# A change to a kernel

A Trainium2 kernel in raw Bass. Each change is traced through the code before it is run; then its result is given, and at the end why.

## The inputs

From the reference program:

~~~python
D_MODEL = 1024
BATCH = 1
SEQ = 128
DEPTH = 2
DEC_BATCH = 1
DEC_SEQ = 512
PAST_LEN = 128
GRID_W = 64
RET_HEADS = 4
RET_DK = 128
RET_DV = 256
RET_QK_W = RET_HEADS * RET_DK
RET_V_W = RET_HEADS * RET_DV
RET_CHUNK = 128
NA_HEADS = 8
NA_DH = 64
NA_W = NA_HEADS * NA_DH
NA_WIN_H = 8
NA_WIN_W = 16
Q_BLOCK = 128
D_FF = -(-8 * D_MODEL // (3 * 256)) * 256
ROPE_BASE = 10000.0
EPS = 1e-6
IN_WIDTHS = (RET_QK_W, RET_QK_W, RET_V_W, RET_V_W, NA_W, NA_W, NA_W)
IN_WIDTH = sum(IN_WIDTHS)
kernel_name = 'hybrid_retention_natten_diffusion_step'
_drawn_inputs = setup_inputs
def setup_inputs(seed: int = 0) -> dict:
    key = jax.random.key(seed)
    ks = jax.random.split(key, 24)
    f32 = jnp.float32
    nrm = lambda k, shape, s: jax.random.normal(k, shape, f32) * s
    gamma0 = 1.0 - 2.0 ** (-5.0 - np.arange(RET_HEADS, dtype=np.float32))
    logit0 = jnp.asarray(np.log(gamma0 / (1.0 - gamma0)), f32)
    return {
        'x_prompt': nrm(ks[0], (BATCH, SEQ, D_MODEL), 1.0),
        'x_sample': nrm(ks[1], (DEC_BATCH, DEC_SEQ, D_MODEL), 1.0),
        'cache_na_k': nrm(ks[2], (DEC_BATCH, DEPTH, PAST_LEN, NA_HEADS, NA_DH), 1.0),
        'cache_na_v': nrm(ks[3], (DEC_BATCH, DEPTH, PAST_LEN, NA_HEADS, NA_DH), 1.0),
        'state_ret': nrm(ks[4], (DEC_BATCH, DEPTH, 2, RET_HEADS, RET_DK, RET_DV), 0.5),
        'c': nrm(ks[5], (DEC_BATCH, D_MODEL), 1.0),
        'c_ctx': nrm(ks[6], (D_MODEL,), 1.0),
        'w_ada': nrm(ks[7], (DEPTH, D_MODEL, 6 * D_MODEL), 0.5 * D_MODEL ** -0.5),
        'b_ada': nrm(ks[8], (DEPTH, 6 * D_MODEL), 0.01),
        'norm_pre_mix': 1.0 + nrm(ks[9], (DEPTH, D_MODEL), 0.05),
        'norm_post_mix': 1.0 + nrm(ks[10], (DEPTH, D_MODEL), 0.05),
        'norm_pre_ffn': 1.0 + nrm(ks[11], (DEPTH, D_MODEL), 0.05),
        'norm_post_ffn': 1.0 + nrm(ks[12], (DEPTH, D_MODEL), 0.05),
        'w_in': nrm(ks[13], (DEPTH, D_MODEL, IN_WIDTH), D_MODEL ** -0.5),
        'ret_decay_logit': logit0[None, None, :] + nrm(ks[14], (DEPTH, 2, RET_HEADS), 0.1),
        'ret_gn_gain': 1.0 + nrm(ks[15], (DEPTH, RET_V_W), 0.05),
        'na_rpb': nrm(ks[16], (DEPTH, NA_HEADS, 2 * NA_WIN_H - 1, 2 * NA_WIN_W - 1), 0.02),
        'w_ret_out': nrm(ks[17], (DEPTH, RET_V_W, D_MODEL), RET_V_W ** -0.5),
        'w_na_out': nrm(ks[18], (DEPTH, NA_W, D_MODEL), NA_W ** -0.5),
        'w_gate': nrm(ks[19], (DEPTH, D_MODEL, 2 * D_MODEL), D_MODEL ** -0.5),
        'w_o': nrm(ks[20], (DEPTH, D_MODEL, D_MODEL), D_MODEL ** -0.5),
        'w_ffn_gate': nrm(ks[21], (DEPTH, D_MODEL, D_FF), D_MODEL ** -0.5),
        'w_ffn_up': nrm(ks[22], (DEPTH, D_MODEL, D_FF), D_MODEL ** -0.5),
        'w_ffn_down': nrm(ks[23], (DEPTH, D_FF, D_MODEL), D_FF ** -0.5),
    }
def setup_inputs(seed=0):
    import zlib
    import numpy as np
    out = dict(_drawn_inputs(seed))
    spreads = {}
    factors = {'norm_post_ffn': 2.787, 'na_rpb': 45.981}
    for name, (base, spread) in spreads.items():
        noise = np.random.default_rng([zlib.crc32(name.encode()), seed]).standard_normal(out[name].shape)
        drawn = base * np.exp(spread * noise) if base else spread * noise
        out[name] = __import__('jax').numpy.asarray(drawn.astype(out[name].dtype))
    for name, factor in factors.items():
        out[name] = (out[name] * factor).astype(out[name].dtype)
    return out
~~~

## The kernel

This version passes the check below. Parts that the changes do not touch are left out, as marked.

~~~python
from contextlib import ExitStack
import numpy as np
import concourse.bass as bass
from concourse import mybir
P = 128
D = 1024
KD = D // P
NS, NP_ = 512, 128
T = NS + NP_
HALF = T // 2
DEPTH = 2
RH, DV = 4, 256
NPAIR = 4
GW, GR = 64, 8
WIN = 16
DFF = 2816
FB = DFF // 256
ADA = 6 * KD
SLAB = 1024
RING, MORE = 4, 4
AHEAD = 3
TILES = T // P
CUT = 3 * P
PER_LAYER = 138
SLABS = DEPTH * PER_LAYER
# ... lines 26 to 28 left out
ADA_RING = 4
# ... lines 30 to 33 left out
SEVENS = 2 * (FB - SEVEN)
# ... lines 35 to 47 left out
BLOCKS = [(0, 2, 0), (0, 3, 1), (1, 3, 1), (2, 2, 2)]
# ... lines 49 to 53 left out
STEPS = NPAIR * 5
# ... lines 55 to 60 left out
        self.step, self.count = step, 0
    def add(self, n=1):
        self.count += n * self.step
    def value(self, more=0):
        return self.count + more * self.step
class Units(Tally):
    def __init__(self, eng, tiles, ready, free):
        super().__init__()
        self.eng, self.tiles, self.ready, self.free = eng, tiles, ready, free
    def tile(self, back=0):
        return self.tiles[(self.count - back) % 2]
# ... lines 72 to 77 stand in the diff
    def get(self):
        self.eng.wait_ge(self.ready, self.count + 1)
        return self.tile()
    def release(self, instruction):
        instruction.then_inc(self.free[self.count % 2], 1)
        self.add()
    def wait_released(self, back):
        self.eng.wait_ge(self.free[(self.count - back) % 2], (self.count - back) // 2 + 1)
def build(nc, x_in, w_main, w_first, w_ada, params, decay, state_in, ctx_k, ctx_v, biases, ccol, cvec,
# ... lines 87 to 89 left out
    with ctx:
# ... lines 91 to 103 left out
        hmh = fixed("hmh", [P, KD, T], F32R)
        hml = fixed("hml", [P, KD, T], F32R)
# ... lines 106 to 115 left out
        ident = fixed("ident", [P, P])
        par = fixed("par", [P, DEPTH, NPAR])
        NL = DEPTH * 2 * RH
# ... lines 119 to 122 left out
        mod = fixed("mod", [P, DEPTH, 6 * KD, 2])
        am1 = fixed("am1", [P, DEPTH, KD, 2])
        am2 = fixed("am2", [P, DEPTH, KD, 2])
        gm1 = fixed("gm1", [P, DEPTH, KD, 2])
        gm2 = fixed("gm2", [P, DEPTH, KD, 2])
# ... lines 128 to 153 left out
        qs, ks = qks[:, 0:T], qks[:, T:]
# ... lines 155 to 248 left out
        wsum = [[em(f"e0{n}", [P, 3, 512], F32R) for n in "hl"],
                [em("e1h", [P, 3, 512], F32R), at("e1l", [P, 3, 512], csb_at + 8 * HALF * 4, F32R)]]
        pm = Map(m1.p - Z + SIX % RING * 2 * SLAB * 4)
        c1 = [pm(f"c1{i}", [P, HALF]) for i in range(2)]
        u2, u3, u4 = (pm(n, [P, HALF]) for n in ("u2", "u3", "u4"))
# ... lines 254 to 271 left out
        tr_ready, tr_free, hmh_ready, hm_ready, z_ready, zh_ready, hm0_ready = sems("tr_ready tr_free hmh_ready hm_ready z_ready zh_ready hm0_ready")
# ... lines 273 to 282 left out
        bias_ready, lin_ready, lin_hi, av_half, av_free = sems("bias_ready lin_ready lin_hi av_half av_free")
        lin_free = [sem(f"lin_free{i}") for i in range(2)]
        nsc_ready, s_ready, e_ready, r_ready, d_ready, t_ready = sems("nsc_ready s_ready e_ready r_ready d_ready t_ready")
# ... lines 286 to 301 left out
        def whole(u, to, special):
            if special:
                return [(u[:, 0, 0:CUT], to[:, 0:CUT]), (u[:, 1, 0:T - CUT], to[:, CUT:T])]
            return [(u[:, :, 0:HALF], halves(to))]
# ... lines 306 to 331 left out
        last, uses = [-1] * (RING + MORE), [0] * (RING + MORE)
        for i in range(SLABS):
            j = i % PER_LAYER
            may = (TURNED[i],) if i in TURNED else range(SIX) if j >= 4 + W_O + KD else range(2) if NARROW - 4 <= j < NARROW - 2 or NARROW <= j < WIDE else range(2, RING) if NARROW - 2 <= j < NARROW else range(RING) if j < WIDE else range(RING + MORE)
            s_ = min(may, key=lambda n: (last[n], n < RING))
            uses[s_] += 1
            slot.append(s_); turn_of.append(uses[s_]); prior.append(last[s_])
            last[s_] = i
        PLACES = [sc[0], sc[1], tp[0], tp[1]]
        def place(r, n):
            return PLACES[(7 * r + n) % 4][:, 0:HALF]
# ... lines 343 to 348 left out
        slab_done = []
        FIRST_ADA = DEPTH * ADA - 2 * KD - LAST_ADA
        ada_slot, ada_turn, ada_prior = [], [], []
        last, uses = [-1] * ADA_RING, [0] * ADA_RING
        for i in range(DEPTH * ADA - 2 * KD):
            beside = i < HEADS_ADA[0] if i < FIRST_ADA else i - FIRST_ADA < HEADS_ADA[1]
            s_ = min(range(2, ADA_RING) if beside else range(ADA_RING), key=lambda n: last[n])
            uses[s_] += 1
            ada_slot.append(s_); ada_turn.append(uses[s_]); ada_prior.append(last[s_])
            last[s_] = i
        @block.tensor
# ... lines 360 to 370 stand in the diff
                        wait_chunk(k)
                    a, n, f, z = w(k), HALF, k == 0, k == chunks - 1
# ... lines 373 to 381 stand in the diff
                pe.wait_ge(w_lo[slot[i]], turn_of[i])
                if index is None:
                    slabs.add()
                hi, lo = (t[slot[i]][:, :].rearrange("p (k n) -> p k n", n=cols) for t in (wh, wl))
# ... lines 386 to 394 stand in the diff
                    a = [tokens(m[:, k, :], t) for m in (hmh, hml)]
                    hi, lo = parts[k // 4]
                    mm = product(out, a, (hi[:, k % 4, :], lo[:, k % 4, :]), k == 0, k == KD - 1)
                return mm
            def values(tokens, first=range(4)):
                parts = [slab(256)[1:] for _ in range(2)]
                for tiles in (first, range(4, 5)):
                    u = U.take()
                    for t in tiles:
                        mm = values_of(u[:, t % 4 // 2, t % 2 * 256:t % 2 * 256 + 256], parts, tokens, t)
                    U.give(mm)
# ... lines 406 to 412 stand in the diff
                    pe.wait_ge(tr_free, i - 1)
                if i >= 2:
                    pe.wait_ge(zv_ready, i - 1)
# ... lines 416 to 423 stand in the diff
                if aside:
                    parts = [slab(256, slabs.count + 2 + n)[1:] for n in range(2)]
                for n in range(2):
                    w, _, _ = slab(P)
                    u = U.take()
                    units.append((u, w))
                    U.add()
                    if aside:
# ... lines 432 to 434 left out
                        if n == 1:
                            mm.then_inc(sums_ready, 1)
                            turn_tile()
                    for k in range(KD):
# ... lines 439 to 446 stand in the diff
                    w3, _, _ = slab(P)
                    pe.wait_ge(tr_free, tiles.count - 1)
                    pe.wait_ge(zv_ready, tiles.count - 1)
                    for k in range(KD):
                        product(sc[0][:, 0:CUT], w3(k), [t[:, k, 0:CUT] for t in (hmh, hml)], k == 0, k == KD - 1)
                for n, (u, w) in enumerate(units):
                    for k in range(KD):
                        if n == 0 and k % 4 == 0:
                            pe.wait_ge(hm_ready, (norm + 1) * 2 * TILES - 1 + k // 4)
                        mm = product(u[:, 1, 0:T - CUT], w(k), [t[:, k, CUT:T] for t in (hmh, hml)], k == 0, k == KD - 1)
                    mm.then_inc(unit_ready, 1)
                    slab_done.append((unit_ready, U.count - 1 + n))
                if norm % 2 == 0:
                    for k in range(KD):
                        mm = product(sc[1][:, 0:T - CUT], w3(k), [t[:, k, CUT:T] for t in (hmh, hml)], k == 0, k == KD - 1)
                    mm.then_inc(third_ready, 1)
                    slab_done.append((third_ready, norm // 2 + 1))
# ... lines 464 to 480 left out
            def filled(n):
                for _ in range(n):
                    pe.transpose(tp[1][:, 0:P], ident[:, :], ident[:, :])
            units = []
            def first_step(n, k):
                if k == 0:
                    w, _, _ = slab(P)
                    units.append((U.take(), w))
# ... lines 489 to 491 left out
                for h in range(2):
                    mm = product(u[:, h, 0:HALF], w(k), [t[:, k, h * HALF:(h + 1) * HALF] for t in (hmh, hml)], k == 0, k == KD - 1)
                if k == KD - 1:
                    mm.then_inc(unit_ready, 1)
                    slab_done.append((unit_ready, n + 1))
            pe.wait_ge(cv_load, 32)
            for t in range(TILES):
                turn_tile()
# ... lines 500 to 511 left out
                first_step(0, c - COLUMN_LAG)
                first_sums(c)
                first_step(1, c - COLUMN_LAG)
                turn_rows(c)
            for k in range(KD - COLUMN_LAG, KD):
# ... lines 517 to 539 stand in the diff
                    pe.wait_ge(st_ready, heads.count)
                    for j in range(4):
                        mm = pe.transpose(tp[1][:, j * P:(j + 1) * P], of_tile(ks[:, 0:NS], j), ident[:, :])
                    mm.then_inc(kt_ready, 1)
                    def score_context():
                        pe.wait_ge(yret_ready, heads.count)
                        product(sc[0][:, 0:P], [t[:, NS:T] for t in (kh, kl)], [t[:, NS:T] for t in (qh, ql)], True, True).then_inc(sc_ready, 1)
                    def score(c):
                        if c == 1:
                            pe.wait_ge(p_full, heads.count * 3 + 1)
                        for n in range(2):
                            mm = product(sc[1 - c][:, n * CHUNK:(n + 1) * CHUNK], [of_tile(t[:, 0:NS], 2 * c + n) for t in (kh, kl)],
# ... lines 552 to 555 left out
                    column()
                    score(1)
                    pe.wait_ge(kz_ready, heads.count + 1)
                    for d in range(2):
                        for n in range(2):
                            mm = product(tp[0][:, d * DV:(d + 1) * DV], [t[:, 2 + 2 * d + n, :] for t in (kzh, kzl)],
                                         [t[:, 2 * d + n, :] for t in (vh, vl)], n == 0, n == 1)
                    mm.then_inc(st_psum, 1)
                    column()
                    for d in range(2):
                        mm = product(tp[1][:, d * DV:(d + 1) * DV], (kzh[:, d, :], kzl[:, d, :]),
                                     (vh[:, 4, :], vl[:, 4, :]), True, True)
                    mm.then_inc(st_psum, 1)
                    u = U.take()
                    pe.wait_ge(p_ready, heads.count * 3 + 1)
                    U.give(product(u[:, 0, 0:DV], (ph[:, 2 * NS:], pl[:, 2 * NS:]), (vh[:, 4, :], vl[:, 4, :]), True, True))
                    u = U.take()
                    pe.wait_ge(s0_ready, heads.count * 2 + 2)
                    pe.wait_ge(qd_ready, heads.count + 1)
                    for j in range(4):
# ... lines 576 to 578 left out
                        for n in range(2):
                            at_ = slice(c * NS + n * CHUNK + j % 2 * P, c * NS + n * CHUNK + j % 2 * P + P)
                            product(out, (ph[:, at_], pl[:, at_]), (vh[:, 2 * c + n, :], vl[:, 2 * c + n, :]), n == 0, False)
                        for d in range(2):
                            state = (s0h, s0l) if d == c else (s1h, s1l)
                            mm = product(out, [of_tile(m[:, d, :], j) for m in (qdh, qdl)], [m[:, d, :] for m in state], False, d == 1)
                    U.give(mm)
# ... lines 586 to 594 stand in the diff
                        w, _, _ = slab(P)
                        linear(w, (yrh, yrl), KD,
                               (lambda k: pe.wait_ge(yr_ready, l * KD + k + 1)) if j == 0 and n == 0 else None)
                        slab_over()
                column()
                column()
                for _ in range(2):
                    values(lambda ap, t: ap[:, t * P:(t + 1) * P])
                lin, av = U.tile(), U.tile(1)
                def half_columns():
                    for _ in range(2):
                        w, _, _ = slab(P)
                        for h in range(2):
# ... lines 608 to 621 stand in the diff
                    if p >= 1 and j < 2:
                        pe.wait_ge(lin_free[j], l * 8 + 2 * p)
                    nqh, nql, nkh, nkl = nqk[p % 2]
                    rows = [slice(64 * hh, 64 * hh + 64) for hh in range(2)]
                    terms = ((0, 0), (0, 1), (1, 0))
                    first, tiles, _ = BLOCKS[j]
                    n = tiles * P
                    for t, (a, b) in enumerate(terms):
                        for hh in range(2):
                            pe.matmul(sc[hh][:, 0:n], (nqh, nql)[a][rows[hh], j * P:(j + 1) * P],
                                      (nkh, nkl)[b][rows[hh], first * P:first * P + n], start=t == 0, stop=t == 2)
                    for t, (a, b) in enumerate(terms):
# ... lines 634 to 636 left out
                    mm.then_inc(nsc_ready, 1)
                    if j == 3:
                        for t, (a, b) in enumerate(terms):
                            for hh in range(2):
# ... lines 641 to 647 stand in the diff
                        g = (l * STEPS + i) * 2 + hh
                        pe.wait_ge(d_ready, g + 1)
                        if g >= 2:
                            pe.wait_ge(pt_ready, g - 1)
# ... lines 652 to 658 stand in the diff
                        pe.wait_ge(av_free, (l * NPAIR + p) * 4)
                    if group == 1:
                        pe.wait_ge(av_free, (l * NPAIR + p) * 4 + hh + 1)
                    def vals(t):
# ... lines 663 to 666 left out
                    else:
# ... lines 668 to 670 left out
                        for n in range(2):
                            at_ = slice((n + 1) * P, (n + 2) * P)
                            parts.append((vals(group * 2 + n), to, pth[hh][:, group, :, at_], ptl[hh][:, group, :, at_]))
                    for n, (val, out, hi, lo) in enumerate(parts):
                        pe.matmul(out, val, hi, start=n == 0, stop=False)
                        mm = pe.matmul(out, val, lo, start=False, stop=n == len(parts) - 1)
# ... lines 677 to 679 left out
                for i in range(STEPS + 2):
                    p = min(i // 5, NPAIR - 1)
                    j = i - p * 5
                    if j == 0:
# ... lines 684 to 694 stand in the diff
                            U.wait_released(1)
                        for hh in range(2):
                            weigh(q, group, hh)
                for J in range(2):
                    for n in range(2 if J == 0 else 0, 4):
# ... lines 700 to 704 left out
                        column()
                    for n in range(2):
                        w, _, _ = slab(256)
                        for c in range(2):
                            linear(lambda k: w(k, c * P), (ynh, ynl), NPAIR,
                                   (lambda k: pe.wait_ge(yn_ready, l * NPAIR + k + 1)) if J == 0 and n == 0 and c == 0 else None)
                        slab_over()
                        if J and n == 0:
                            pe.wait_ge(gm_ready, l + 1)
                            for m in range(4):
# ... lines 715 to 721 stand in the diff
                            parts.append(slab(D)[1:])
                            pe.wait_ge(m_ready, l * KD + k + 1)
                        hi, lo = parts[k]
# ... lines 725 to 731 stand in the diff
                    return mm
                units = []
                for t, part in ((0, range(KD - 1)), (1, range(4)), (0, range(KD - 1, KD)), (1, range(4, KD))):
                    if part[0] == 0:
                        units.append(U.take())
                        U.add()
                    mm = mixer_part(units[t], t, part)
                    if part[-1] == KD - 1:
                        mm.then_inc(unit_ready, 1)
                for t in range(2, TILES):
# ... lines 742 to 756 stand in the diff
                    weights = [slab(512)[1:] for _ in range(2)]
                    for t in range(TILES):
                        u = U.take()
                        U.give(down_tile(u, b, t, weights, True, True))
                    slab_over(2)
                    downs.add()
                def seven(r):
# ... lines 764 to 768 left out
                    b11, b21, b22 = ([m[:, k:k + 4, h * HALF:h * HALF + HALF] for m in (hmh, hml)] for k, h in ((0, 0), (4, 0), (4, 1)))
                    t1_, t2_, t3_, t4_ = tsum
                    def quarters(n, w, of):
                        for k in range(4):
                            mm = product(place(r, n), [m[:, k * P:k * P + P] for m in w], [m[:, k, :] for m in of], k == 0, k == 3)
# ... lines 774 to 797 left out
                    slab_done.extend([(seven_done, 7 * (r + 1))] * 2)
                def gate_up(b):
                    if b < SEVEN:
                        for _ in range(4):
                            column()
# ... lines 803 to 806 left out
                column()
                for b in range(1, FB - 1):
                    gate_up(b)
                    down(b - 1)
                gate_up(FB - 1)
                pe.wait_ge(hid_ready, downs.value(1) * 2)
                weights = [slab(512)[1:] for _ in range(2)]
                units = []
                for t in range(2):
                    units.append(U.take())
                    U.add()
                    down_tile(units[t], FB - 2, t, weights, True, False)
                pe.wait_ge(hid_ready, downs.value(2) * 2)
                last_weights = [slab(512)[1:] for _ in range(2)]
                for t in range(2):
                    down_tile(units[t], FB - 1, t, last_weights, False, True).then_inc(unit_ready, 1)
# ... lines 823 to 831 stand in the diff
        def _(sp):
            def weights(i):
                if prior[i] >= 0:
                    sp.wait_ge(*slab_done[prior[i]])
                if i == ASIDE:
                    sp.wait_ge(hid_ready, 2 * FB)
# ... lines 838 to 845 left out
            sp.dma_start(ident[:, :], ident_in).then_inc(cv_load, 16)
            for i, ts in enumerate((slice(0, 1), slice(1, 3), slice(3, TILES))):
                sp.dma_start(x[:, ts, :], x_in[:, ts, :]).then_inc(x_part[i], 16)
            for c in range(KD):
                if c in (2, 3):
                    weights(c - 2)
                sp.dma_start(wf[c][:, :, :], w_first[c]).then_inc(first_in[c], 16)
            for i in range(2, SLABS):
                weights(i)
# ... lines 855 to 859 left out
        def _(g):
# ... lines 861 to 869 left out
            def modulation(n):
                for _ in range(n):
# ... lines 872 to 876 left out
            for l in range(DEPTH):
# ... lines 878 to 895 left out
                for p in range(NPAIR):
                    for kind in range(3):
                        if p:
                            g.wait_ge(s_ready, (l * STEPS + (p - 1) * 5 + (1, 3, 5)[kind]) * 2)
# ... lines 900 to 936 left out
                if l < DEPTH - 1:
                    g.wait_ge(xn_ready, (2 * l + 1) * TILES + 3)
                    constants_of_heads()
            g.wait_ge(st_saved, 16 * DEPTH * RH)
            for i in range(2):
                g.wait_ge(nk_saved[i], 16 * DEPTH * NPAIR // 2)
            g.wait_ge(nv_saved, 16 * DEPTH)
        @block.scalar
        def _(act):
            U = Units(act, unit, unit_ready, unit_free)
            slabs, heads, lins, squares, tiles, hids = (Tally() for _ in range(6))
# ... lines 948 to 961 left out
            def modulated(t, scale, shift):
                i = tiles.count
                n = 1 if t == TILES - 1 else 0
                act.wait_ge(tr_ready, i + 1)
# ... lines 966 to 971 left out
            def modulated_high(t):
                i = tiles.count
                act.wait_ge(tr_free, i + 1)
                act.activation(hmh[:, 0:4, t * P:(t + 1) * P], zs[:, 0:4, :], ACT.Copy).then_inc(hmh_ready, 1)
                act.wait_ge(zv_ready, i + 1)
                act.activation(hmh[:, 4:8, t * P:(t + 1) * P], zs[:, 4:8, :], ACT.Copy).then_inc(hmh_ready, 1)
# ... lines 978 to 984 left out
            def features_first(t):
                act.wait_ge(tr_ready, t + 1)
# ... lines 987 to 994 left out
            def first_high(k):
                act.wait_ge(z_ready, k + 1)
                act.activation(hmh[:, k, :], xt[:, k, :], ACT.Copy).then_inc(zh_ready, 1)
# ... lines 998 to 1020 left out
            for l in range(DEPTH):
# ... lines 1022 to 1177 left out
                lin, av = U.tile(), U.tile(1)
                def half_column(p, h):
                    view = lin[:, lins.count % 2, 0:HALF]
                    act.wait_ge(lin_ready, lins.count + 1)
                    if p == NPAIR - 1:
                        act.activation(gate4[:, h // 2, h % 2 * HALF:(h % 2 + 1) * HALF], view, ACT.Copy).then_inc(lin_free[lins.count % 2], 1)
# ... lines 1184 to 1189 left out
                def turned_high(i, hh):
                    p, j = divmod(i, 5)
                    group, n = (0, 0, 1, 1, 2)[j], width(j)
                    act.wait_ge(t_ready, (l * STEPS + i) * 2 + hh + 1)
# ... lines 1194 to 1197 left out
                for i in range(STEPS + 3):
# ... lines 1199 to 1201 left out
                    if i < STEPS:
                        n = width(j)
                        for hh in range(2):
                            v = j * 2 + hh
                            act.wait_ge(s_ready, (l * STEPS + i) * 2 + hh + 1)
# ... lines 1207 to 1272 left out
                def gate_up(b, more=4):
                    for n in range(2):
# ... lines 1275 to 1280 left out
                        if third:
                            act.activation(sig[:, 0:CUT], sc[0][:, 0:CUT], ACT.Silu)
                            act.activation(sig[:, CUT:T], sc[1][:, 0:T - CUT], ACT.Silu).then_inc(third_free, 1)
# ... lines 1284 to 1360 left out
                for t in range(TILES + 1):
                    if t < TILES:
                        U.add()
                        U.wait_released(1)
                        if l == 0 and t >= 2:
                            act.wait_ge(tr_ready, tiles.count)
# ... lines 1367 to 1380 left out
                    if l == 0 and t < TILES - 1:
                        act.wait_ge(rr_ready, squares.count)
                        act.activation(xs[tiles.count % 2][:, :], x[:, t, :], ACT.Copy, scale=rr2[:, t:t + 1]).then_inc(xs_ready, 1)
        @block.vector
        def _(dve):
            U = Units(dve, unit, unit_ready, unit_free)
            slabs, heads, lins, roots, hids, tiles, tiles_z, his, adas, layer, lows, merges = (Tally() for _ in range(12))
# ... lines 1388 to 1395 left out
            def low_of_merged(c):
                merges.add()
                dve.wait_ge(m_hi, merges.count)
                lo(ml[:, c, :], merged[:, c, :], mh[:, c, :]).then_inc(m_ready, 1)
            def lo(out, full, hi):
# ... lines 1401 to 1417 left out
            def scaled(t):
                inverse(rr2, rt2, t)
                i = tiles.count
                if i >= TILES:
                    dve.wait_ge(tr_ready, i - 1)
# ... lines 1423 to 1425 left out
            def modulated(t, scale, shift):
                i = tiles_z.count
                n = 1 if t == TILES - 1 else 0
                dve.wait_ge(tr_ready, TILES + i + 1)
# ... lines 1430 to 1435 left out
            def modulated_low(t):
                dve.wait_ge(zv_ready, TILES + tiles_z.count + 1)
                for half in (slice(0, 4), slice(4, 8)):
                    lows.add()
                    dve.wait_ge(hmh_ready, lows.count)
                    lo(hml[:, half, t * P:(t + 1) * P], zs[:, half, :], hmh[:, half, t * P:(t + 1) * P]).then_inc(hm_ready, 1)
# ... lines 1442 to 1521 left out
            def features_last(t):
                dve.wait_ge(tr_ready, t + 1)
# ... lines 1524 to 1539 left out
            def first_low(c):
                dve.wait_ge(zh_ready, c + 1)
                lo(hml[:, c, :], xt[:, c, :], hmh[:, c, :]).then_inc(hm0_ready, 1)
# ... lines 1543 to 1566 left out
            for l in range(DEPTH):
                dve.wait_ge(const_in, (l + 1) * CONSTS)
                for h in range(RH):
# ... lines 1570 to 1595 left out
                    lo(chunk_major(qkl[:, QK_PARTS[0]]), by_chunk(qks[:, QK_PARTS[0]]), chunk_major(qkh[:, QK_PARTS[0]])).then_inc(qk_ready, 1)
                    dve.wait_ge(qk_hi, heads.count * 2 + 2)
                    lo(qkl[:, QK_PARTS[1]], qks[:, QK_PARTS[1]], qkh[:, QK_PARTS[1]]).then_inc(qk_ready, 1)
                    if h == 0:
                        split()
                    def decayed():
# ... lines 1602 to 1608 left out
                        lo(qdl[:, 1, :], ksw[:, :], qdh[:, 1, :]).then_inc(qd_ready, 1)
# ... lines 1610 to 1624 left out
                    lo(s0l[:, :, :], s0r[:, :, :], s0h[:, :, :]).then_inc(s0_ready, 1)
# ... lines 1626 to 1635 left out
                    def p_lo(n):
                        w, at_ = (NS, (n - 1) * NS) if n else (P, 2 * NS)
                        dve.wait_ge(p_hi, heads.count * 3 + n + 1)
                        lo(pl[:, at_:at_ + w], pst[:, n % 2, 0:w], ph[:, at_:at_ + w]).then_inc(p_ready, 1)
# ... lines 1640 to 1642 left out
                    lo(kzl[:, :, :], kz[:, :, :], kzh[:, :, :]).then_inc(kz_ready, 1)
# ... lines 1644 to 1659 left out
                    lo(s1l[:, :, :], s0r[:, :, :], s1h[:, :, :]).then_inc(s0_ready, 1)
# ... lines 1661 to 1663 left out
                def low_parts(of):
                    for c in of:
                        dve.wait_ge(yr_hi, l * KD + c + 1)
                        lo(yrl[:, c, :], yret[:, c, :], yrh[:, c, :]).then_inc(yr_ready, 1)
# ... lines 1668 to 1695 left out
                for n in range(2):
# ... lines 1697 to 1707 left out
                    if n == 0:
                        split(2)
                        dve.wait_ge(ctx_hi, 2 * l + 1)
                        lo(cvl, heads_of(cvr[:, :], 4)[:, 0], cvh).then_inc(ctx_ready, 1)
                        dve.wait_ge(ctx_hi, 2 * l + 2)
                        lo(ckl[:, :, :], ckr[:, :, :], ckh[:, :, :]).then_inc(ctx_ready, 1)
                lin, av = U.tile(), U.tile(1)
                dve.drain()
                def half_column(p, h):
                    if p < NPAIR - 1:
                        hi, to = (nqk[(p + 1) % 2][h // 2 * 2 + i][:, h % 2 * HALF:(h % 2 + 1) * HALF] for i in range(2))
                        dve.wait_ge(lin_hi, l * 12 + p * 4 + h + 1)
                        dve.scalar_tensor_tensor(out=to, in0=lin[:, lins.count % 2, 0:HALF], scalar=-Q_SCALE if h < 2 else 1.0,
                                                 in1=f32(hi), op0=ALU.mult, op1=ALU.subtract).then_inc(lin_free[lins.count % 2], 1)
                    lins.add()
                def turned_low(i, hh):
                    j = i % 5
                    group, n = (0, 0, 1, 1, 2)[j], width(j)
                    hi, to = (m[hh][:, group, j % 2, 0:n] for m in (pth, ptl)) if j < 4 else (pch[hh][:, :], pcl[hh][:, :])
                    dve.wait_ge(pt_hi, (l * STEPS + i) * 2 + hh + 1)
                    lo(to, tp[hh][:, 0:n], hi).then_inc(pt_ready, 1)
# ... lines 1729 to 1734 left out
                for i in range(STEPS + 3):
                    p, j = divmod(i, 5)
                    if i < STEPS:
# ... lines 1738 to 1740 left out
                        dve.wait_ge(nsc_ready, l * STEPS + i + 1)
                        for hh in range(2):
                            v, g = j * 2 + hh, (l * STEPS + i) * 2 + hh
                            if g >= 2:
                                dve.wait_ge(t_ready, g - 1)
# ... lines 1746 to 1765 left out
                for c in range(NPAIR):
                    dve.wait_ge(yn_hi, l * NPAIR + c + 1)
                    lo(ynl[:, c, :], yna[:, c, :], ynh[:, c, :]).then_inc(yn_ready, 1)
# ... lines 1769 to 1839 left out
                def low_of_tokens(of):
                    for n in of:
                        dve.wait_ge(ts_hi, 4 * l + (0, 1, 3, 2)[n] + 1)
                        lo(tsum[n][1], whole_sums[n], tsum[n][0]).then_inc(ts_ready, 1)
                def gate_up(b, more=4):
                    for n in range(2):
# ... lines 1846 to 1865 left out
                        lo(hidl[:, b % 2, n, :], sig[:, :], hidh[:, b % 2, n, :]).then_inc(hid_ready, 1)
# ... lines 1867 to 1886 left out
                def pair_low(r, part):
                    i = slabs.count
                    if part < 2:
# ... lines 1890 to 1892 left out
                        lo(wl[j][:, :], raw[j][:, :], wh[j][:, :]).then_inc(w_lo[j], 1)
                    else:
                        dve.wait_ge(ws_hi, l * SEVENS + r + 1)
                        hi, low = wsum[r % 2]
                        lo(low[:, :, :], wwhole[r % 2][:, :, :], hi[:, :, :]).then_inc(ws_ready, 1)
# ... lines 1898 to 1904 left out
                def low_of_hidden(b):
                    for n in range(2):
                        hids.add()
                        dve.wait_ge(hid_hi, hids.count)
                        lo(hidl[:, b % 2, n, :], sigs[n][:, :], hidh[:, b % 2, n, :]).then_inc(hid_ready, 1)
# ... lines 1910 to 1970 left out
                for t in range(TILES + 1):
# ... lines 1972 to 1981 left out
                    if l == 0 and t == TILES:
                        for n in range(2):
                            wait_hi()
                            lo(vl[:, 2 * n, :], U.tile(-n)[:, 1, 256:512], vh[:, 2 * n, :])
# ... lines 1986 to 2060 left out
def kernel(**inputs):
# ... lines 2062 to 2086 left out
    for name in list(arrays):
        arrays[name] = np.ascontiguousarray(arrays[name])
        args.append(nc.dram_tensor(name, arrays[name].shape, mybir.dt.from_np(arrays[name].dtype), kind="ExternalInput").ap())
    args += [nc.dram_tensor(name, shape, F32, kind="ExternalOutput").ap() for name, shape in outs.items()]
    args.append(nc.dram_tensor("x_keep", (P, TILES, D), F32, kind="Internal").ap())
    args.append(nc.dram_tensor("g_rows", (DEPTH, 2, 2, D), F32, kind="Internal").ap())
# ... lines 2093 to 2100 left out
~~~

## The check

Each version is built for the chip and then run in the instruction-level simulator with its race detector on. The run must end, and the outputs must be finite and agree with the reference within bounds. A version can fail by a data race, a semaphore race, a deadlock, NaN or inf, wrong values, a read of memory that it has not written, or a refusal by the build. The simulator fills memory that was never written with NaN and refuses most reads of bytes that still belong to an earlier tile.

## Change 1, to the kernel above

~~~diff
--- before.py
+++ after.py
@@ -72,6 +72,9 @@
     def take(self):
         self.eng.wait_ge(self.free[self.count % 2], self.count // 2)
         return self.tile()
+    def take_next(self):
+        self.eng.wait_ge(self.free[(self.count + 1) % 2], (self.count + 1) // 2)
+        return self.tile(1)
     def give(self, instruction):
         instruction.then_inc(self.ready, 1)
         self.add()
@@ -360,11 +363,20 @@
         def _(pe):
             U = Units(pe, unit, unit_ready, unit_free)
             slabs, heads, lins, downs, tiles = (Tally() for _ in range(5))
-            def product(out, a, b, first, last):
+            def product(out, a, b, first, last, turns=iter(())):
                 pe.matmul(out, a[0], b[0], start=first, stop=False)
+                next(turns, None)
                 pe.matmul(out, a[0], b[1], start=False, stop=False)
-                return pe.matmul(out, a[1], b[0], start=False, stop=last)
-            def linear(w, acts, chunks, wait_chunk=None):
+                next(turns, None)
+                mm = pe.matmul(out, a[1], b[0], start=False, stop=last)
+                next(turns, None)
+                return mm
+            def later(n, turns):
+                for _ in range(n):
+                    yield
+                for mm in turns:
+                    yield mm
+            def linear(w, acts, chunks, wait_chunk=None, turns=iter(())):
                 u = U.take()
                 for k in range(chunks):
                     if wait_chunk:
@@ -373,9 +385,12 @@
                     xs = [[t[:, k, h * n:(h + 1) * n] for t in acts] for h in range(2)]
                     for h in range(2):
                         pe.matmul(u[:, h, 0:n], a[0], xs[h][0], start=f, stop=False)
+                        next(turns, None)
                         pe.matmul(u[:, h, 0:n], a[0], xs[h][1], start=False, stop=False)
+                        next(turns, None)
                     for h in range(2):
                         mm = pe.matmul(u[:, h, 0:n], a[1], xs[h][0], start=False, stop=z)
+                        next(turns, None)
                 U.give(mm)
             def slab(cols, index=None):
                 i = slabs.count if index is None else index
@@ -386,9 +401,9 @@
                 return lambda k, c=0: (hi[:, k, c:c + P], lo[:, k, c:c + P]), hi, lo
             def slab_over(n=1):
                 slab_done.extend([(unit_ready, U.count)] * n)
-            def column(wait_chunk=None):
+            def column(turns=iter(())):
                 w, _, _ = slab(P)
-                linear(w, (hmh, hml), KD, wait_chunk)
+                linear(w, (hmh, hml), KD, turns=turns)
                 slab_over()
             def values_of(out, parts, tokens, t):
                 for k in range(KD):
@@ -406,7 +421,7 @@
                 slab_over(2)
             def head_tokens(ap, j):
                 return of_tile(ap[:, 0:NS], j) if j < 4 else ap[:, NS:T]
-            def turn_tile():
+            def tile_turns():
                 i = tiles.count
                 pe.wait_ge(xs_ready, i + 1)
                 if i >= 2:
@@ -416,8 +431,13 @@
                 of = xu[:, i, :] if i < TILES else xs[i % 2][:, :]
                 for c in range(KD):
                     mm = pe.transpose(banks(i)[c // 4][:, c % 4 * P:(c % 4 + 1) * P], of[:, c * P:(c + 1) * P], ident[:, :])
-                mm.then_inc(tr_ready, 1)
-                tiles.add()
+                    if c == KD - 1:
+                        mm.then_inc(tr_ready, 1)
+                        tiles.add()
+                    yield
+            def turn_tile():
+                for _ in tile_turns():
+                    pass
             def first_columns(norm):
                 units = []
                 aside = norm % 2
@@ -439,8 +459,9 @@
                         if n == 0 and k % 4 == 0:
                             pe.wait_ge(hm_ready, norm * 2 * TILES + 5 + k // 4)
                         if n == 0 and k == 4:
-                            turn_tile()
-                        product(u[:, 0, 0:CUT], w(k), [t[:, k, 0:CUT] for t in (hmh, hml)], k == 0, k == KD - 1)
+                            turns = tile_turns()
+                        product(u[:, 0, 0:CUT], w(k), [t[:, k, 0:CUT] for t in (hmh, hml)], k == 0, k == KD - 1,
+                                turns if n == 0 and k >= 4 else iter(()))
                 if not aside:
                     turn_tile()
                 if norm % 2 == 0:
@@ -517,23 +538,26 @@
                 for n in range(2):
                     first_step(n, k)
             for l in range(DEPTH):
-                def turn_head():
+                def head_turns():
                     pe.wait_ge(yn_scaled, heads.count)
                     pe.wait_ge(p_full, heads.count * 3)
-                    u = U.take()
+                    u = U.take_next()
                     for t in range(TILES):
                         for c in range(2):
                             out = u[:, c, t * P:(t + 1) * P] if t < 4 else sc[0][:, c * P:(c + 1) * P]
-                            mm = pe.transpose(out, y[:, t, c * P:(c + 1) * P], ident[:, :])
-                    U.give(mm)
+                            yield pe.transpose(out, y[:, t, c * P:(c + 1) * P], ident[:, :])
+                def column_and_head():
+                    turns = head_turns()
+                    column(later(6 * KD - 2 * TILES + 1, turns))
+                    for mm in turns:
+                        U.give(mm)
                 for h in range(RH):
                     if h == 0:
                         if l:
                             first_columns(2 * l - 1)
                     else:
                         column()
-                        column()
-                        turn_head()
+                        column_and_head()
                     values(head_tokens, (1, 3) if l and h == 0 else range(4))
                     pe.wait_ge(qk_ready, heads.count * 2 + 2)
                     pe.transpose(tp[0][:, 0:P], ks[:, NS:T], ident[:, :])
@@ -586,9 +610,10 @@
                     heads.add()
                 for j in range(2):
                     column()
-                    column()
                     if j == 0:
-                        turn_head()
+                        column_and_head()
+                    else:
+                        column()
                     column()
                     column()
                     for n in range(4):
@@ -608,14 +633,16 @@
                             bank = lins.count % 2
                             pe.wait_ge(lin_free[bank], lins.count // 2)
                             for k in range(KD):
-                                mm = product(lin[:, bank, 0:HALF], w(k), [t[:, k, h * HALF:(h + 1) * HALF] for t in (hmh, hml)],
-                                             k == 0, k == KD - 1)
-                                if k == KD - 1:
-                                    mm.then_inc(lin_ready, 1)
-                                    lins.add()
-                                    if h == 1:
-                                        slab_done.append((lin_ready, lins.count))
-                                yield
+                                a, b = w(k), [t[:, k, h * HALF:(h + 1) * HALF] for t in (hmh, hml)]
+                                for n, (x, y_) in enumerate(((0, 0), (0, 1), (1, 0))):
+                                    last = k == KD - 1 and n == 2
+                                    mm = pe.matmul(lin[:, bank, 0:HALF], a[x], b[y_], start=k == 0 and n == 0, stop=last)
+                                    if last:
+                                        mm.then_inc(lin_ready, 1)
+                                        lins.add()
+                                        if h == 1:
+                                            slab_done.append((lin_ready, lins.count))
+                                    yield
                 def score(i):
                     p, j = divmod(i, 5)
                     pe.wait_ge(s_ready, (l * STEPS + i) * 2)
@@ -641,7 +668,7 @@
                                 mm = pe.matmul(sc[hh][:, CTX_SCORES], (nqh, nql)[a][rows[hh], NS:T], (nkh, nkl)[b][rows[hh], NS:T],
                                                start=t == 0, stop=t == 2)
                         mm.then_inc(nsc_ready, 1)
-                def turn(i):
+                def turns_of(i):
                     j = i % 5
                     tiles = [BLOCKS[j][0] + n for n in range(BLOCKS[j][1])] + ["ctx"] if j < 4 else [4]
                     for hh in range(2):
@@ -652,7 +679,9 @@
                         for n, t in enumerate(tiles):
                             to = PLACE[j][t] if j < 4 else 0
                             mm = pe.transpose(tp[hh][:, to * P:(to + 1) * P], s[:, hh, n * P:(n + 1) * P], ident[:, :])
-                        mm.then_inc(t_ready, 1)
+                            if n == len(tiles) - 1:
+                                mm.then_inc(t_ready, 1)
+                            yield
                 def weigh(p, group, hh):
                     pe.wait_ge(pt_ready, (l * STEPS + p * 5 + (1, 3, 4)[group]) * 2 + hh + 1)
                     if group == 0:
@@ -684,11 +713,13 @@
                         source, done = half_columns(), 0
                     if i < STEPS and j < 4:
                         score(i)
-                    if 1 <= i <= STEPS:
-                        turn(i - 1)
+                    turns = turns_of(i - 1) if 1 <= i <= STEPS else iter(())
                     due = pieces(p, j)
-                    for _ in range(due - done):
+                    for _ in range(3 * (due - done)):
                         next(source)
+                        next(turns, None)
+                    for _ in turns:
+                        pass
                     done = due
                     for q, group in weighed_at(i):
                         if i == 3:
@@ -715,7 +746,7 @@
                                 mm = pe.transpose(tp[0][0:KD, m * P:(m + 1) * P], (gm1, gm2)[m // 2][:, l, :, m % 2], ident[:, :])
                             mm.then_inc(turned, 1)
                 parts = []
-                def mixer_part(u, t, ks):
+                def mixer_part(u, t, ks, turns=iter(())):
                     cols = slice(t * P, (t + 1) * P)
                     for k in ks:
                         if k == len(parts):
@@ -725,7 +756,7 @@
                         for h in range(2):
                             ns = slice(h * 512, h * 512 + 512)
                             mm = product(u[:, h, :], (mh[:, k, cols], ml[:, k, cols]), (hi[:, 0, ns], lo[:, 0, ns]),
-                                         k == 0, k == KD - 1)
+                                         k == 0, k == KD - 1, turns)
                         if t == TILES - 1 and k < KD - 1:
                             mm.then_inc(wo_done, 1)
                             slab_done.append((wo_done, l * (KD - 1) + k + 1))
@@ -742,15 +773,14 @@
                     u = U.take()
                     before = (6, 3, 2)[t - 2]
                     mixer_part(u, t, range(before))
-                    turn_tile()
-                    U.give(mixer_part(u, t, range(before, KD)))
+                    U.give(mixer_part(u, t, range(before, KD), tile_turns()))
                 slab_over()
-                def down_tile(u, b, t, weights, first, last):
+                def down_tile(u, b, t, weights, first, last, turns=iter(())):
                     for n in range(2):
                         hi, lo = weights[n]
                         for k in range(2):
                             mm = product(u[:, n, :], [m[:, b % 2, k, t * P:(t + 1) * P] for m in (hidh, hidl)],
-                                         (hi[:, k, :], lo[:, k, :]), first and k == 0, last and k == 1)
+                                         (hi[:, k, :], lo[:, k, :]), first and k == 0, last and k == 1, turns)
                     return mm
                 def down(b):
                     pe.wait_ge(hid_ready, downs.value(1) * 2)
@@ -823,9 +853,7 @@
                 for t in range(2, TILES):
                     u = U.take()
                     down_tile(u, FB - 2, t, weights, True, False)
-                    if l < DEPTH - 1:
-                        turn_tile()
-                    U.give(down_tile(u, FB - 1, t, last_weights, False, True))
+                    U.give(down_tile(u, FB - 1, t, last_weights, False, True, tile_turns() if l < DEPTH - 1 else iter(())))
                 slab_over(4)
                 downs.add(2)
         @block.sync
~~~

### Trace

1. Hunks, in the diff's order.
- `take_next`: waits on `free` of the other unit slot and returns `tile(1)`.
- `product`, `later`, `linear`: `next(turns, None)` after matmuls. `linear` writes `u[:, h, :]`.
- `column`: its parameter becomes `turns`.
- `tile_turns`: the tile transposes become a generator over `banks(i)`, `xs_ready`, `tr_ready`, `tiles`.
- `first_columns`: the turn is spread over k = 4..6.
- `head_turns`, `column_and_head`: ten transposes into the other unit and `sc[0]`.
- j loop: the second column of j = 0 carries the head turn.
- `half_columns`: yields per matmul on the `lin` banks.
- `turns_of`: a yield per transpose into `tp[hh]`, with `t_ready`.
- Step loop: `3 * (due - done)` source pieces interleaved with turns.
- `mixer_part`, `down_tile`: `tile_turns()` passed into the second part.

2. `take_next` slot. Take count c = 10. The column's `take` uses slot 0 and waits free[0] >= 5. `take_next` waits free[(11)%2] >= 11//2 = 5, and `tile(1)` is tiles[(10-1)%2] = tiles[1]. A `take` at count 11 would wait free[1] >= 5 and return tiles[1]. With c = 11, it waits free[0] >= 6 and returns tiles[0], again as a `take` at 12 would. The slot and the value match for both parities.

3. Count of turns in `column_and_head`. `linear` calls `next` 4 + 2 = 6 times per k, so 48 times. `later` yields empty 6*8 - 10 + 1 = 39 times. Calls 40 to 48 emit nine transposes. Then `U.give(mm)` of the column raises `unit_ready` to c + 1, and `slab_over` records `(unit_ready, c+1)`. The loop `for mm in turns: U.give(mm)` resumes the same generator, emits the tenth transpose and raises the semaphore to c + 2. Does the discarded `later` close `turns`? It iterates with `for`, not `yield from`, and the local name `turns` holds the generator, so it stays open. Exactly one `give` follows. The unit's consumer waits for c + 2, attached to the last transpose; the Trainium skill's TensorE page says matmuls complete in program order, so all ten have landed.

4. Are transposes inside the column's accumulation harmful? The column accumulates in both banks of tiles[c%2]; the transposes go to tiles[(c+1)%2] and `sc[0]`. The Trainium skill's PSUM page gives a `first_mm` clear the scope of one bank by the quadrants written. The buses are different banks, so no partial sum of the column loses its bits. `sc[0]` is still guarded by `p_full >= heads.count*3`, waited before the first transpose.

5. Can the head turn's earlier waits block? The column at c now completes only after `yn_scaled >= heads.count`, `p_full` and the release of unit c - 1. Unit c - 1 was given before, and a consumer's `get` for c needs its own count to pass it. It could hang if the producer of `yn_scaled`, or work that it waits for, handled column c first. The lines of that producer are left out; no printed line puts a wait for column c before it. This remains a residual risk, not a finding.

6. `tile_turns`. Eight transposes, c = 0..7. At c = 7 `tr_ready` is raised and `tiles.add()` runs before the eighth yield, so eight calls suffice. In `first_columns`, n = 0, k = 4..7 gives 4*3 = 12 calls. Mixer: t = 2 has k = 6, 7, two halves, three matmuls: 12; t = 3 has 5*6 = 30; t = 4 has 6*6 = 36. `down_tile`: 2*2*3 = 12. Each exhausts the generator. The next reader of `tiles.count`, the `tr_free` wait before `w3`, comes after both turns. `turn_tile` drains the generator completely in the other places.

7. Returned instruction. `product` returns the third matmul saved in `mm` before the following `next`. So `wo_done` and `unit_ready` still attach to a product's last matmul and not to a transpose. The generator starts after the first matmul of its part, with its `xs_ready` wait there; the former turn stood one matmul earlier. The first part of the tile was already issued in both versions, and the unit was incomplete in both.

8. `half_columns`. Two slabs, two halves, eight k and three terms give 96 yields, against 32 before. The terms (0,0), (0,1), (1,0) equal those of `product`; `start` holds only for k = 0, n = 0 and `stop` for k = 7, n = 2. `lin_ready` and `lins.add()` happen before that yield. With `pieces` ending at no more than the former 32, the calls total at most 96, so `next(source)` does not run dry. `n` and `last` are local to the generator.

9. `turns_of`. For j < 4 there are at most 3 + 1 tiles per hh, so up to eight transposes; for j = 4, two. `t_ready` rises on the last one of each hh. The trailing `for _ in turns` drains the rest, also at i = 20 where `due - done` may be 0. `weigh` comes after it. Transposes go to `tp[hh]`, the sources to `lin`, so again there are separate banks.

10. Does a source piece before the turn make a cycle? DVE at step i waits `t_ready >= g - 1`; for i = 6, hh = 0, l = 0, g = 12, this is 11, the first turn of step 5. PE at step 6 may first wait `lin_free[bank]`. Half 0 and half 1 of a pair are covered: `score` at j = 0 and 1 already waits `lin_free[j] >= l*8 + 2p` before the turn. A half starting later, bank 0 again, needs half 0 of the same pair released, which finished in an earlier step. If it starts beyond eight matmuls into the step, the turn is already issued. The placement of `half_column` in the DVE loop is left out, as is `pieces`; the printed waits show prompt release, since half 3 must be freed before `score` of j = 1. The slab wait on `w_lo` stands in the same position, with the split also left out. No printed line forms a cycle.

11. Callers. `column(wait_chunk)` lost its argument; every printed call is `column()`. The three `linear` calls with a chunk wait use `linear` directly, whose fourth parameter remains. The j loop keeps four columns at each j. `turn_head` and `turn` have no printed callers left. Operands of every transpose are unchanged, so the engine rules see nothing new.

12. Weighing. Counts, slots and increments all match. The riskiest new access is the head transposes into the other unit during an unfinished column, closed by `free[(self.count + 1) % 2] >= (self.count + 1) // 2`. What remains is a hang through left-out ordering of `yn_scaled` or `lin_free`. The forecast is a pass.

Verdict before the run: it passes the check (chance of passing: 84 in 100).

### Result

The version passed the check. It also gave the right result on a Trainium2 chip.

## Why change 1 passed

A near version deadlocked:

~~~text
DeadlockException: Deadlock detected!
simulate(): machine quiescent with 43 timeline(s) still parked — deadlock:
  core 0 I-15833: parked on SemWait { wait: SyncWait { sync_type: semaphore, id: 146, ant_name: Some("unit_ready"), wait_mode: sem_ge_imm, wait_value: Some(22), wait_reg: None }, receive_overhead_ns: 0 }
  core 0 I-1587: parked on SemWait { wait: SyncWait { sync_type: semaphore, id: 192, ant_name: Some("p_full"), wait_mode: sem_ge_imm, wait_value: Some(7), wait_reg: None }, receive_overhead_ns: 29 }
~~~

From that version to this one:

~~~diff
--- before.py
+++ after.py
@@ -375,5 +375,6 @@
                 for _ in range(n):
                     yield
-                yield from turns
+                for mm in turns:
+                    yield mm
             def linear(w, acts, chunks, wait_chunk=None, turns=iter(())):
                 u = U.take()
~~~

The easiest place to break is the tail of the head turn. `linear` calls `next(turns, None)` 6 times for each of 8 k, so 48 times. `later(6 * KD - 2 * TILES + 1, turns)` yields empty 39 times, so calls 40 to 48 emit nine of the ten transposes. The tenth, and the only `U.give(mm)` of that unit, come from `for mm in turns` after `column` has returned and dropped the `later` generator.

The printed `for mm in turns: yield mm` inside `later` keeps this right. The caller's name `turns` still holds the inner generator, so dropping `later` leaves it open.

By Python's rule, closing a generator suspended in `yield from` closes the inner one too. In the near version the final loop therefore found nothing. The tenth transpose and its `unit_ready` increment were never built, while the consumers still counted that unit. The message shows a wait for `unit_ready` at 22 and one for `p_full` at 7. The latter is `heads.count * 3 + 1` at head 2, likely the PE wait in `score(1)`. The message names no pair; likely each side waits for what the missing unit put out of step.

The other unit is protected by `take_next`, which waits on its own slot's `free`.

The trace in hindsight. The forecast was right. Step 3 decided it: it counts 48 calls, 39 empty ones and nine transposes, and asks whether dropping `later` closes `turns`. That is exactly the line on which the near version differs.

Step 11 has one false statement and one count that the printed code does not support. "every printed call is `column()`": `column(later(6 * KD - 2 * TILES + 1, turns))` is also printed. "The three `linear` calls with a chunk wait": two are printed, on `yrh` and on `ynh`.

Step 10 says that the slab wait on `w_lo` "stands in the same position". Within `half_columns` it does, but not against the turn: `turn(i - 1)` used to come before every `next(source)` of the step, and now the first `next(source)`, with the slab wait when it starts a slab, comes before the first transpose.

Step 5 rested on the left-out producer of `yn_scaled`, and step 10 on the left-out `pieces` and the left-out place of the vector engine's `half_column`. The result settles both hang doubts for this build and for the chip run made.

To carry over. When transposes are drawn from a generator wrapped in another and the rest is drained afterwards, check whether dropping the wrapper closes the inner one (`yield from` does, a `for` loop over a generator still held elsewhere does not), and count which instruction carries the semaphore increment.
